# Wider range of second-block weight splits assigned to the pool engine instead of the vector engine

A Trainium2 kernel in raw Bass, reviewed for correctness before it was run.

## The reference

~~~python
import jax, jax.numpy as jnp
from jax import lax
import numpy as np
import math
D_MODEL = 1024
BATCH = 1
SEQ = 512
DEPTH = 1
EPS = 1e-6
CONV_WIDTH = D_MODEL
CONV_K = 3
GDN_HEADS = 8
GDN_DK = 128
GDN_DV = 128
GDN_CONV_K = 4
GDN_CHUNK = 64
GDN_QK = GDN_HEADS * GDN_DK
GDN_VW = GDN_HEADS * GDN_DV
D_FF = 256 * ((8 * D_MODEL // 3 + 255) // 256)
FFN_CONV_K = 3
IN_SPLITS = (CONV_WIDTH, CONV_WIDTH, CONV_WIDTH, GDN_QK, GDN_QK, GDN_VW, GDN_VW, GDN_HEADS, GDN_HEADS, D_MODEL, D_MODEL)
IN_WIDTH = sum(IN_SPLITS)
def _split_points():
    pts, acc = [], 0
    for w in IN_SPLITS[:-1]:
        acc += w
        pts.append(acc)
    return pts
def rmsnorm(x, g):
    xf = x.astype(jnp.float32)
    y = xf * lax.rsqrt(jnp.mean(xf * xf, axis=-1, keepdims=True) + EPS)
    return (y * g.astype(jnp.float32)).astype(x.dtype)
def l2norm(x):
    return x * lax.rsqrt(jnp.sum(x * x, axis=-1, keepdims=True) + EPS)
def causal_dwconv(x, w):
    K = w.shape[0]
    S = x.shape[1]
    xp = jnp.pad(x, ((0, 0), (K - 1, 0), (0, 0)))
    return sum(xp[:, j:j + S] * w[j] for j in range(K))
def short_conv_branch(bg, cg, xv, conv_w):
    return bg * causal_dwconv(cg * xv, conv_w)
def gated_delta_rule_chunked(q, k, v, g, beta):
    Bsz, S, H, dk = q.shape
    dv = v.shape[-1]
    C = GDN_CHUNK
    N = S // C
    def chunks(t):
        return t.reshape(Bsz, N, C, H, *t.shape[3:]).swapaxes(2, 3)
    q, k, v, g, beta = (chunks(t) for t in (q, k, v, g, beta))
    G = jnp.cumsum(g, axis=-1)
    tril = jnp.tril(jnp.ones((C, C), dtype=bool))
    strict = jnp.tril(jnp.ones((C, C), dtype=bool), -1)
    decay = jnp.exp(jnp.where(tril, G[..., :, None] - G[..., None, :], -jnp.inf))
    k_beta = k * beta[..., None]
    v_beta = v * beta[..., None]
    L = jnp.where(strict, jnp.einsum('bnhid,bnhjd->bnhij', k_beta, k) * decay, 0.0)
    eye = jnp.eye(C, dtype=q.dtype)
    rhs = jnp.concatenate([v_beta, k_beta * jnp.exp(G)[..., None]], axis=-1)
    sol = lax.linalg.triangular_solve(eye + L, rhs, left_side=True, lower=True)
    u, w = sol[..., :dv], sol[..., dv:]
    A_qk = jnp.einsum('bnhid,bnhjd->bnhij', q, k) * decay
    q_dec = q * jnp.exp(G)[..., None]
    G_last = G[..., -1:]
    k_dec = k * jnp.exp(G_last - G)[..., None]
    def step(state, inp):
        q_c, k_c, u_c, w_c, A_c, gl = inp
        v_new = u_c - jnp.einsum('bhcd,bhde->bhce', w_c, state)
        o = jnp.einsum('bhcd,bhde->bhce', q_c, state) + jnp.einsum('bhij,bhje->bhie', A_c, v_new)
        state = state * jnp.exp(gl)[..., None] + jnp.einsum('bhcd,bhce->bhde', k_c, v_new)
        return state, o
    xs = tuple(jnp.moveaxis(t, 1, 0) for t in (q_dec, k_dec, u, w, A_qk, G_last))
    state0 = jnp.zeros((Bsz, H, dk, dv), dtype=q.dtype)
    _, o = lax.scan(step, state0, xs)
    return o.transpose(1, 0, 3, 2, 4).reshape(Bsz, S, H, dv)
def gdn_branch(q, k, v, z, a, b, conv_w, A_log, dt_bias, norm_g):
    Bsz, S, _ = q.shape
    dtype = q.dtype
    f32 = jnp.float32
    qkv = jax.nn.silu(causal_dwconv(jnp.concatenate([q, k, v], axis=-1), conv_w))
    q, k, v = jnp.split(qkv, [GDN_QK, 2 * GDN_QK], axis=-1)
    q = l2norm(q.reshape(Bsz, S, GDN_HEADS, GDN_DK).astype(f32)) * (GDN_DK ** -0.5)
    k = l2norm(k.reshape(Bsz, S, GDN_HEADS, GDN_DK).astype(f32))
    v = v.reshape(Bsz, S, GDN_HEADS, GDN_DV).astype(f32)
    beta = jax.nn.sigmoid(b.astype(f32))
    g = -jnp.exp(A_log.astype(f32)) * jax.nn.softplus(a.astype(f32) + dt_bias.astype(f32))
    o = gated_delta_rule_chunked(q, k, v, g, beta)
    o = o * lax.rsqrt(jnp.mean(o * o, axis=-1, keepdims=True) + EPS) * norm_g.astype(f32)
    o = o * jax.nn.silu(z.reshape(Bsz, S, GDN_HEADS, GDN_DV).astype(f32))
    return o.reshape(Bsz, S, GDN_VW).astype(dtype)
def conv_ffn(h, w_up, conv_w, w_down):
    up = causal_dwconv(h @ w_up, conv_w)
    gate, val = jnp.split(up, [D_FF], axis=-1)
    return (jax.nn.silu(gate) * val) @ w_down
def first_inputs(seed: int = 0) -> dict:
    key = jax.random.key(seed)
    ks = jax.random.split(key, 16)
    f32 = jnp.float32
    nrm = lambda k, shape, scale: jax.random.normal(k, shape, f32) * scale
    x = jax.random.normal(ks[0], (BATCH, SEQ, D_MODEL), f32)
    norm_mix_g = 1.0 + nrm(ks[1], (DEPTH, D_MODEL), 0.02)
    w_in = nrm(ks[2], (DEPTH, D_MODEL, IN_WIDTH), D_MODEL ** -0.5)
    conv_a_w = nrm(ks[3], (DEPTH, CONV_K, CONV_WIDTH), CONV_K ** -0.5)
    gdn_conv_w = nrm(ks[4], (DEPTH, GDN_CONV_K, 2 * GDN_QK + GDN_VW), GDN_CONV_K ** -0.5)
    gdn_A_log = jnp.log(jax.random.uniform(ks[5], (DEPTH, GDN_HEADS), f32, 1.0, 16.0))
    dt = jnp.exp(jax.random.uniform(ks[6], (DEPTH, GDN_HEADS), f32, np.log(1e-3), np.log(1e-1)))
    gdn_dt_bias = dt + jnp.log(-jnp.expm1(-dt))
    gdn_norm_g = 1.0 + nrm(ks[7], (DEPTH, GDN_DV), 0.02)
    w_a_out = nrm(ks[8], (DEPTH, CONV_WIDTH, D_MODEL), CONV_WIDTH ** -0.5)
    w_b_out = nrm(ks[9], (DEPTH, GDN_VW, D_MODEL), GDN_VW ** -0.5)
    w_o = nrm(ks[10], (DEPTH, D_MODEL, D_MODEL), D_MODEL ** -0.5)
    norm_ffn_g = 1.0 + nrm(ks[11], (DEPTH, D_MODEL), 0.02)
    w_up = nrm(ks[12], (DEPTH, D_MODEL, 2 * D_FF), D_MODEL ** -0.5)
    ffn_conv_w = nrm(ks[13], (DEPTH, FFN_CONV_K, 2 * D_FF), FFN_CONV_K ** -0.5)
    w_down = nrm(ks[14], (DEPTH, D_FF, D_MODEL), D_FF ** -0.5)
    norm_final_g = 1.0 + nrm(ks[15], (D_MODEL,), 0.02)
    return {"x": x, "norm_mix_g": norm_mix_g, "w_in": w_in, "conv_a_w": conv_a_w,
            "gdn_conv_w": gdn_conv_w, "gdn_A_log": gdn_A_log, "gdn_dt_bias": gdn_dt_bias,
            "gdn_norm_g": gdn_norm_g, "w_a_out": w_a_out, "w_b_out": w_b_out, "w_o": w_o,
            "norm_ffn_g": norm_ffn_g, "w_up": w_up, "ffn_conv_w": ffn_conv_w, "w_down": w_down,
            "norm_final_g": norm_final_g}
def first_block(x, norm_mix_g, w_in, conv_a_w, gdn_conv_w, gdn_A_log, gdn_dt_bias, gdn_norm_g,
              w_a_out, w_b_out, w_o, norm_ffn_g, w_up, ffn_conv_w, w_down, norm_final_g):
    pts = _split_points()
    for l in range(DEPTH):
        h = rmsnorm(x, norm_mix_g[l])
        proj = h @ w_in[l]
        bg, cg, xv, q, k, v, z, a, b, ga, gb = jnp.split(proj, pts, axis=-1)
        y_a = short_conv_branch(bg, cg, xv, conv_a_w[l]) @ w_a_out[l]
        y_b = gdn_branch(q, k, v, z, a, b, gdn_conv_w[l], gdn_A_log[l], gdn_dt_bias[l],
                         gdn_norm_g[l]) @ w_b_out[l]
        mix = jax.nn.sigmoid(ga) * y_a + jax.nn.sigmoid(gb) * y_b
        x = x + mix @ w_o[l]
        h = rmsnorm(x, norm_ffn_g[l])
        x = x + conv_ffn(h, w_up[l], ffn_conv_w[l], w_down[l])
    return rmsnorm(x, norm_final_g)
CHUNK = 64
HEAD_DIM = 64
POOL_WINDOWS = (2, 4, 8, 16)
POOL_WIDTH = D_MODEL // 4
POOL_GROUP = POOL_WIDTH // len(POOL_WINDOWS)
DSA_WIDTH = 3 * D_MODEL // 8
DSA_HEADS = DSA_WIDTH // HEAD_DIM
FOX_WIDTH = 3 * D_MODEL // 8
FOX_HEADS = FOX_WIDTH // HEAD_DIM
MIX_WIDTH = POOL_WIDTH + DSA_WIDTH + FOX_WIDTH
IDX_HEADS = 8
IDX_DIM = 32
DSA_TOPK_MAX = 256
DSA_QBLOCK = 32
FOX_QBLOCK = 128
RMS_EPS = 1e-6
IN_SIZES = (
    POOL_WIDTH, POOL_WIDTH,
    DSA_WIDTH, DSA_WIDTH, DSA_WIDTH, DSA_WIDTH,
    IDX_HEADS * IDX_DIM, IDX_DIM, IDX_HEADS,
    FOX_WIDTH, FOX_WIDTH, FOX_WIDTH, FOX_WIDTH,
    FOX_HEADS,
)
IN_COLS = 2 * POOL_WIDTH + 4 * DSA_WIDTH + IDX_HEADS * IDX_DIM + IDX_DIM + IDX_HEADS + 4 * FOX_WIDTH + FOX_HEADS
def rmsnorm_2(x, g):
    xf = x.astype(jnp.float32)
    y = xf * lax.rsqrt(jnp.mean(xf * xf, axis=-1, keepdims=True) + RMS_EPS)
    return (y * g.astype(jnp.float32)).astype(x.dtype)
def split_columns(z):
    parts = []
    off = 0
    for n in IN_SIZES:
        parts.append(z[..., off:off + n])
        off += n
    return parts
def pool_mixer(v, w_grp, scale):
    B, L, _ = v.shape
    vf = v.astype(jnp.float32)
    cs = jnp.pad(jnp.cumsum(vf, axis=1), ((0, 0), (1, 0), (0, 0)))
    t = jnp.arange(L)
    outs = []
    for gi, w in enumerate(POOL_WINDOWS):
        sl = slice(gi * POOL_GROUP, (gi + 1) * POOL_GROUP)
        c = cs[:, :, sl]
        lo = jnp.maximum(t + 1 - w, 0)
        win_sum = c[:, t + 1] - c[:, lo]
        cnt = (t + 1 - lo).astype(jnp.float32)[None, :, None]
        outs.append(win_sum / cnt - vf[:, :, sl])
    p = jnp.stack(outs, axis=2).astype(v.dtype)
    y = jnp.einsum('blgc,gcd->blgd', p, w_grp).reshape(B, L, POOL_WIDTH)
    return y * scale
def dsa_mixer(q, k, v, iq, ik, iw, topk):
    B, L, H, dh = q.shape
    n_blocks = L // DSA_QBLOCK
    key_pos = jnp.arange(L)
    sm_scale = 1.0 / math.sqrt(dh)
    gather = jax.vmap(lambda arr, idx: arr[idx])
    def block(bi):
        start = bi * DSA_QBLOCK
        qb = lax.dynamic_slice_in_dim(q, start, DSA_QBLOCK, axis=1)
        iqb = lax.dynamic_slice_in_dim(iq, start, DSA_QBLOCK, axis=1)
        iwb = lax.dynamic_slice_in_dim(iw, start, DSA_QBLOCK, axis=1)
        qpos = start + jnp.arange(DSA_QBLOCK)
        limit = (qpos // CHUNK + 1) * CHUNK
        dots = jnp.einsum('bqhd,bsd->bqhs', iqb, ik).astype(jnp.float32)
        score = jnp.einsum('bqh,bqhs->bqs', iwb.astype(jnp.float32), jax.nn.relu(dots))
        admissible = key_pos[None, None, :] < limit[None, :, None]
        score = jnp.where(admissible, score, -jnp.inf)
        _, sel = lax.top_k(score, topk)
        valid = sel < limit[None, :, None]
        kg = gather(k, sel)
        vg = gather(v, sel)
        s = jnp.einsum('bqhd,bqkhd->bqhk', qb, kg).astype(jnp.float32) * sm_scale
        s = jnp.where(valid[:, :, None, :], s, -jnp.inf)
        p = jax.nn.softmax(s, axis=-1).astype(v.dtype)
        return jnp.einsum('bqhk,bqkhd->bqhd', p, vg)
    o = lax.map(block, jnp.arange(n_blocks))
    return jnp.transpose(o, (1, 0, 2, 3, 4)).reshape(B, L, H, dh)
def fox_mixer(q, k, v, log_f):
    B, L, H, dh = q.shape
    sm_scale = 1.0 / math.sqrt(dh)
    F = jnp.transpose(jnp.cumsum(log_f, axis=1), (0, 2, 1))
    outs = []
    for bi in range(L // FOX_QBLOCK):
        s0 = bi * FOX_QBLOCK
        e = s0 + FOX_QBLOCK
        s = jnp.einsum('bqhd,bkhd->bhqk', q[:, s0:e], k[:, :e]).astype(jnp.float32) * sm_scale
        s = s + F[:, :, s0:e, None] - F[:, :, None, :e]
        mask = jnp.arange(s0, e)[:, None] >= jnp.arange(e)[None, :]
        s = jnp.where(mask[None, None], s, -jnp.inf)
        p = jax.nn.softmax(s, axis=-1).astype(v.dtype)
        outs.append(jnp.einsum('bhqk,bkhd->bqhd', p, v[:, :e]))
    return jnp.concatenate(outs, axis=1)
def second_inputs(seed: int = 0) -> dict:
    key = jax.random.key(seed)
    ks = jax.random.split(key, 9)
    x = jax.random.normal(ks[0], (BATCH, SEQ, D_MODEL), jnp.float32)
    w_in = jax.random.normal(ks[1], (DEPTH, D_MODEL, IN_COLS), jnp.float32) * D_MODEL ** -0.5
    norm_g = 1.0 + 0.02 * jax.random.normal(ks[2], (DEPTH, D_MODEL), jnp.float32)
    pool_w = jax.random.normal(ks[3], (DEPTH, len(POOL_WINDOWS), POOL_GROUP, POOL_GROUP), jnp.float32) * POOL_GROUP ** -0.5
    pool_scale = 1.0 + 0.1 * jax.random.normal(ks[4], (DEPTH, POOL_WIDTH), jnp.float32)
    fox_bf = 3.0 + 0.5 * jax.random.normal(ks[5], (DEPTH, FOX_HEADS), jnp.float32)
    w_out = jax.random.normal(ks[6], (DEPTH, MIX_WIDTH, D_MODEL), jnp.float32) * MIX_WIDTH ** -0.5
    final_g = 1.0 + 0.02 * jax.random.normal(ks[7], (D_MODEL,), jnp.float32)
    return {'x': x, 'w_in': w_in, 'norm_g': norm_g, 'pool_w': pool_w, 'pool_scale': pool_scale,
            'fox_bf': fox_bf, 'w_out': w_out, 'final_g': final_g}
def second_block(x, w_in, norm_g, pool_w, pool_scale, fox_bf, w_out, final_g):
    B, L, _ = x.shape
    topk = min(DSA_TOPK_MAX, L // 4)
    idx_w_scale = IDX_HEADS ** -0.5
    for layer in range(DEPTH):
        h = rmsnorm_2(x, norm_g[layer])
        z = jnp.einsum('bld,dc->blc', h, w_in[layer])
        (pv, pg, dq, dk, dv, dg, iq, ik, iw, fq, fk, fv, fg, ff) = split_columns(z)
        a_out = pool_mixer(pv, pool_w[layer], pool_scale[layer]) * jax.nn.silu(pg)
        b_o = dsa_mixer(dq.reshape(B, L, DSA_HEADS, HEAD_DIM), dk.reshape(B, L, DSA_HEADS, HEAD_DIM),
                        dv.reshape(B, L, DSA_HEADS, HEAD_DIM), iq.reshape(B, L, IDX_HEADS, IDX_DIM),
                        ik, iw * idx_w_scale, topk)
        b_out = b_o.reshape(B, L, DSA_WIDTH) * jax.nn.silu(dg)
        log_f = jax.nn.log_sigmoid(ff.astype(jnp.float32) + fox_bf[layer].astype(jnp.float32))
        c_o = fox_mixer(fq.reshape(B, L, FOX_HEADS, HEAD_DIM), fk.reshape(B, L, FOX_HEADS, HEAD_DIM),
                        fv.reshape(B, L, FOX_HEADS, HEAD_DIM), log_f)
        c_out = c_o.reshape(B, L, FOX_WIDTH) * jax.nn.silu(fg)
        mixed = jnp.concatenate([a_out, b_out, c_out], axis=-1)
        x = x + jnp.einsum('blc,cd->bld', mixed, w_out[layer])
    return rmsnorm_2(x, final_g)
def setup_inputs(seed=0):
    out = dict(first_inputs(seed))
    for name, value in second_inputs(seed + 1).items():
        if name != "x":
            out[name + "_2"] = value
    return out
def reference(
    x, norm_mix_g, w_in, conv_a_w, gdn_conv_w, gdn_A_log, gdn_dt_bias, gdn_norm_g, w_a_out,
    w_b_out, w_o, norm_ffn_g, w_up, ffn_conv_w, w_down, norm_final_g, w_in_2, norm_g_2,
    pool_w_2, pool_scale_2, fox_bf_2, w_out_2, final_g_2,
):
    x = first_block(
        x, norm_mix_g, w_in, conv_a_w, gdn_conv_w, gdn_A_log, gdn_dt_bias, gdn_norm_g, w_a_out,
        w_b_out, w_o, norm_ffn_g, w_up, ffn_conv_w, w_down, norm_final_g,
    )
    return second_block(
        x, w_in_2, norm_g_2, pool_w_2, pool_scale_2, fox_bf_2, w_out_2, final_g_2,
    )
_drawn_inputs = setup_inputs
def setup_inputs(seed=0):
    import zlib
    import numpy as np
    out = dict(_drawn_inputs(seed))
    spreads = {}
    factors = {'gdn_norm_g': 7.622, 'norm_ffn_g': 3.721, 'norm_g_2': 5.373, 'final_g_2': 2.808}
    for name, (base, spread) in spreads.items():
        noise = np.random.default_rng([zlib.crc32(name.encode()), seed]).standard_normal(out[name].shape)
        drawn = base * np.exp(spread * noise) if base else spread * noise
        out[name] = __import__('jax').numpy.asarray(drawn.astype(out[name].dtype))
    for name, factor in factors.items():
        out[name] = (out[name] * factor).astype(out[name].dtype)
    return out
~~~

## The kernel before

This version passed the check below.

Parts that the change does not touch are left out, as marked.

~~~python
from contextlib import ExitStack
import concourse.bass as bass
from concourse import mybir
P = 128
F32 = mybir.dt.float32
F32R = mybir.dt.float32r
ALU = mybir.AluOpType
ACT = mybir.ActivationFunctionType
AX_X = mybir.AxisListType.X
ds = bass.ds
T = 512
TC = T // P
D = 1024
KD = D // P
HEADS = 8
FF = 2816
FB = FF // P
EPS = 1e-6
NEG = -1.0e30
A_BG, A_CG, A_XV, A_Q, A_K, A_V, A_Z = (i * D for i in range(7))
A_AB = 7 * D
A_GA = A_AB + 2 * HEADS
A_GB = A_GA + D
H_HI, H_LO = 0, KD
YA_HI, YA_LO = 2 * KD, 3 * KD
YB_HI, YB_LO = 4 * KD, 5 * KD
MIX_HI, MIX_LO = 2 * KD, 3 * KD
FF_CUT = (12, 10)
FF_HI, FF_LO = 2 * KD, 4 * KD
SLOTS_A = 4 * KD
C_G, C_NEGE, C_E, C_BETA, C_BKD, C_EL = (TC * i for i in range(6))
N_COL = 6 * TC
N_TAP = 3 * 4 + 3
R_MIX_G = 0
R_CONV_A = 8
R_CONV_G = 32
R_FFN_G = 128
R_CONV_F = 136
R_FIN_G = R_CONV_F + 3 * 2 * FB
R_G2 = R_FIN_G + 8
R_PSC = R_G2 + 8
R_GDN_G = R_PSC + 2
R_END = R_GDN_G + 1
PAR_DMAS = 13
HX = 6
GROUPS = HX
IDX_HEADS = 8
TOPK = 128
FILL, TAKEN = -3.0e38, -3.3e38
B_PV, B_PG, B_DQ, B_DK, B_DV, B_DG, B_IQ = 0, 256, 512, 896, 1280, 1664, 2048
B_IK, B_IW, B_FQ, B_FK, B_FV, B_FG, B_FF = 2304, 2336, 2344, 2728, 3112, 3496, 3880
B_END = B_FF + HX
SEL_AT = [P * c * (c + 1) // 2 for c in range(TC + 1)]
Z_UNITS = ([("thin", 0, 0), ("iq", 0, B_IQ), ("iq", 1, B_IQ + P)]
# ... lines 55 to 58 left out
W_ORDER = (5, 6, 7, 2, 3, 4, 0, 1)
MASKED = -3.0e38
# ... lines 61 to 68 left out
Z_READER = readers()
def reads_of(what):
    return [count for (name, _, _), (_, count) in zip(Z_UNITS, Z_READER) if name == what]
Q_READ, V_READ, G_READ, PV_READ, PG_READ = (reads_of(w) for w in ("q", "v", "g", "pv", "pg"))
# ... lines 73 to 118 left out
def hybrid_block_kernel(nc, x, norm_mix_g, w_in, conv_a_w, gdn_conv_w, gdn_A_log, gdn_dt_bias, gdn_norm_g,
                        w_a_out, w_b_out, w_o, norm_ffn_g, w_up, ffn_conv_w, w_down, norm_final_g,
                        w_in_2, norm_g_2, pool_w_2, pool_scale_2, fox_bf_2, w_out_2, final_g_2, out):
    with ExitStack() as ctx:
        def sb(name, shape, dt=F32):
            return ctx.enter_context(nc.sbuf_tensor(name, shape, dt))
        def sem(name):
            return ctx.enter_context(nc.semaphore(name))
# ... lines 127 to 140 left out
        KT = sb("KT", [P, TC, P])
        QT = sb("QT", [P, TC, P])
        dec = sb("dec", [P, TC, P])
        LT = sb("LT", [P, TC, P])
        AT = sb("AT", [P, TC, P])
# ... lines 146 to 148 left out
        S = sb("S", [P, P])
# ... lines 150 to 165 left out
        rows8 = sb("rows8", [P, 2 * HEADS + 6])
        ss = sb("ss", [P, 4, TC])
        rr = sb("rr", [P, 8, TC])
        mhalf = sb("mhalf", [P, 2 * TC])
        eps_one = sb("eps_one", [P, TC])
        eps_head = sb("eps_head", [P, TC])
        small = sb("small", [P, 80])
        ob = sb("ob", [P, TC, P])
        yb = Vt[:].rearrange("p c j -> p (c j)")
        guard = nc.sbuf_tensor("act_b", [P, 2 * KD, T], F32R)
        act_b = guard.__enter__()
        guard.__exit__(None, None, None)
        selb = sb("selb", [P, SEL_AT[TC]])
        pT = sb("pT", [P, TC, T])
        cbias = sb("cbias", [P, T])
        vraw = sb("vraw", [P, T])
        pw = sb("pw", [P, 2, P])
        gfin = sb("gfin", [P, D])
        wk = sb("wk", [P, D])
        frow = sb("frow", [HX, 2, T])
        outs = gate[:].rearrange("p (c a) t -> p c (a t)", c=TC)
        def slot(n):
            return act_a[:, n, :] if n < SLOTS_A else act_b[:, n - SLOTS_A, :]
        def flat(t):
            return t[:].rearrange("p c j -> p (c j)")
        def ring(g, what):
            return gate[:, 4 * (g % 2) + what, :]
        vt = (Kt, Vt)
        iq = (flat(KT), flat(QT))
        ikz = (flat(dec), flat(LT), flat(AT), flat(Ti))
        iwff = Ui
        relu = (flat(Yb), zs[:])
        prob = (qc[:], kc[:], flat(Yb), zs[:])
        sg = (vc, cx)
        ot = ca
        pvb = flat(KT)
        wins = ((flat(QT), flat(dec)), (flat(LT), flat(AT)))
        gb = ctx.enter_context(nc.psum_tensor("gb", [P, 4, T], F32))
        gd = ctx.enter_context(nc.psum_tensor("gd", [P, 4, T], F32))
        xin = gate[:].rearrange("p (c a) t -> p c (a t)", c=TC)
        prow = Kt[:].rearrange("p c j -> p (c j)")
        def wide(ap):
            return ap.unsqueeze(2).to_broadcast([P, TC, P])
        def over(ap):
            return ap.unsqueeze(1).to_broadcast([P, TC, P])
        def halved(ap, l, right=0):
            w = 2 << l
            v = ap.rearrange("p (b j) -> p b j", j=2 * w)
            return v[:, :, right * w:right * w + w]
        def bank(t):
            return t.rearrange("p (c j) -> p c j", c=TC)
        raw_landed = [sem(f"raw_landed{i}") for i in range(4)]
        hi_ready = sem("hi_ready")
        split_ready = sem("split_ready")
        unit_done = sem("unit_done")
        out_read = sem("out_read")
        x_landed = [sem(f"x_landed{i}") for i in range(KD // 2)]
        par_landed = sem("par_landed")
        prow_clear = sem("prow_clear")
        pool_order = sem("pool_order")
        dve_order = sem("dve_order")
        masks_ready = sem("masks_ready")
        x_turned = sem("x_turned")
        xT_ready = sem("xT_ready")
        par_turned = sem("par_turned")
        par_ready = sem("par_ready")
        xsq_ready = sem("xsq_ready")
        xsq_used = sem("xsq_used")
        xss_ready = sem("xss_ready")
        sq_added = sem("sq_added")
        xr_ready = sem("xr_ready")
        xrb_ready = sem("xrb_ready")
        xrb_kept = sem("xrb_kept")
        hn_ready = sem("hn_ready")
        hn_hi = sem("hn_hi")
        h_ready = sem("h_ready")
        ab_ready = sem("ab_ready")
        ab_turned = sem("ab_turned")
        abt_ready = sem("abt_ready")
        ab_exp = sem("ab_exp")
        ab_g = sem("ab_g")
        gcum_done = sem("gcum_done")
        gcum_sb = sem("gcum_sb")
        cols_exp = sem("cols_exp")
        taps_ready = sem("taps_ready")
        tap_first = sem("tap_first")
        conv_done = sem("conv_done")
        conv_silu = sem("conv_silu")
        z_ready = sem("z_ready")
        ga_ready = sem("ga_ready")
        cg_ready = sem("cg_ready")
        cg_copied = sem("cg_copied")
        ya_ready = sem("ya_ready")
        ya_hi = sem("ya_hi")
        ya_lo = sem("ya_lo")
        hc_ready = sem("hc_ready")
        kq_turned = sem("kq_turned")
        sq_ready = sem("sq_ready")
        ss_ready = sem("ss_ready")
        r_ready = sem("r_ready")
        gb_done = sem("gb_done")
        arg_ready = sem("arg_ready")
        dec_ready = sem("dec_ready")
        decb_ready = sem("decb_ready")
        tok_ready = sem("tok_ready")
        back_done = sem("back_done")
        kt_ready = sem("kt_ready")
        kk_done = sem("kk_done")
        lt_ready = sem("lt_ready")
        u_ready = sem("u_ready")
        u_turned = sem("u_turned")
        t_first = sem("t_first")
        t_ready = sem("t_ready")
        v_turned = sem("v_turned")
        vtok_ready = sem("vtok_ready")
        y_done = sem("y_done")
        ym_ready = sem("ym_ready")
        z_done = sem("z_done")
        vn_done = sem("vn_done")
        vn_ready = sem("vn_ready")
        vd_ready = sem("vd_ready")
        av_done = sem("av_done")
        su_done = sem("su_done")
        s_ready = sem("s_ready")
        ks_done = sem("ks_done")
        rhs_ready = sem("rhs_ready")
        qs_ready = sem("qs_ready")
        o_ready = sem("o_ready")
        osq_ready = sem("osq_ready")
        oss_ready = sem("oss_ready")
        or_ready = sem("or_ready")
        on_ready = sem("on_ready")
        o_turned = sem("o_turned")
        yb_ready = sem("yb_ready")
        yb_hi = sem("yb_hi")
        yb_lo = sem("yb_lo")
        gb_tanh = sem("gb_tanh")
        mix_ready = sem("mix_ready")
        mix_hi = sem("mix_hi")
        mix_lo = sem("mix_lo")
        xT_norm = sem("xT_norm")
        up_first = sem("up_first")
        up_conv = sem("up_conv")
        up_silu = sem("up_silu")
        up_ready = sem("up_ready")
        up_hi = sem("up_hi")
        up_lo = sem("up_lo")
        iw_extra = sem("iw_extra")
        late_landed = sem("late_landed")
        late_clear = sem("late_clear")
        pads_ready = sem("pads_ready")
        z_read = sem("z_read")
        z_read_v = sem("z_read_v")
        iw_turned = sem("iw_turned")
        iw_split = sem("iw_split")
        f_exp = sem("f_exp")
        f_ready = sem("f_ready")
        f_cum = sem("f_cum")
        f_tok = sem("f_tok")
        f_turned = sem("f_turned")
        f_rows = sem("f_rows")
        f_put = [sem(f"f_put{g}") for g in range(3)]
        score_done = sem("score_done")
        relu_ready = sem("relu_ready")
        relu_used = sem("relu_used")
        sel_ready = sem("sel_ready")
        v_turn_done = sem("v_turn_done")
        v_ready = sem("v_ready")
        s_done = sem("s_done")
        max_ready = sem("max_ready")
        exp_ready = sem("exp_ready")
        p_ready = sem("p_ready")
        p_turned = sem("p_turned")
        pT_ready = sem("pT_ready")
        pv_done = sem("pv_done")
        ot_ready = sem("ot_ready")
        m_hi = sem("m_hi")
        m_lo = sem("m_lo")
        win_ready = sem("win_ready")
        pool_done = sem("pool_done")
        tile_done = sem("tile_done")
        osq = sem("osq")
        orr = sem("orr")
        outs_ready = sem("outs_ready")
        out_sent = sem("out_sent")
        def blocks(w):
            return w[0].rearrange("(k p) n -> p k n", p=P)
        w_in_v, w_a_v, w_b_v, w_o_v = blocks(w_in), blocks(w_a_out), blocks(w_b_out), blocks(w_o)
        w_up_v, w_dn_v = blocks(w_up), blocks(w_down)
        N_AB = 0
        N_B = 1
        N_C1 = N_B + 8 * HEADS
        N_C2 = N_C1 + KD
        N_D = N_C2 + 2 * KD
        N_UP = [N_D + KD, 0]
        N_DN = [N_UP[0] + 2 * FF_CUT[0], 0]
        N_UP[1] = N_DN[0] + 2 * KD
        N_DN[1] = N_UP[1] + 2 * FF_CUT[1]
        N_Z = N_DN[1] + 2 * KD
        N_W = N_Z + len(Z_UNITS)
        POOL_SPLITS = range(N_Z + 9, N_Z + 20)
        plan = schedule()
        R_C2 = KD
        R_D = R_C2 + KD
        R_UP = [R_D + KD, R_D + KD + FF_CUT[0] + KD]
        R_DN = [R_UP[0] + FF_CUT[0], R_UP[1] + FF_CUT[1]]
        B_COLS = (A_Q, A_K, A_V, A_CG, A_XV, A_BG, A_GA, A_Z)
        block = ctx.enter_context(nc.Block())
        @block.sync
        def _(sp):
            def load(n, i, src, k=KD):
                if not isinstance(n, int) or n >= 4:
                    sp.wait_ge(split_ready, n - 3)
                dst = raw[:, i % 4, 0:k * P].rearrange("p (k n) -> p k n", k=k)
                sp.dma_start(dst, src).then_inc(raw_landed[i % 4], 16)
            xv = x[0].rearrange("(c p) d -> p c d", p=P)
            for i in range(KD // 2):
                cols = slice(2 * P * i, 2 * P * (i + 1))
                sp.dma_start(xin[:, :, cols], xv[:, :, cols]).then_inc(x_landed[i], 16)
            sp.wait_ge(prow_clear, 1)
            r = 0
            for src, n in ((norm_mix_g[0], 8), (conv_a_w[0].rearrange("k c -> (k c)"), 24),
                           (gdn_conv_w[0].rearrange("k c -> (k c)"), 96), (norm_ffn_g[0], 8),
                           (ffn_conv_w[0].rearrange("k c -> (k c)"), 3 * 2 * FB), (norm_final_g, 8), (norm_g_2[0], 8),
                           (pool_scale_2[0], 2), (gdn_norm_g[0], 1)):
                v = src.rearrange("(r p) -> r p", p=P)
                done = 0
                while done < n:
                    m = min(n - done, P - r % P)
                    sp.dma_start(prow[r % P:r % P + m, r // P * P:r // P * P + P],
                                 v[done:done + m, :]).then_inc(par_landed, 16)
                    r, done = r + m, done + m
            assert r == R_END
            for src, at, n in ((gdn_A_log, 0, 8), (gdn_dt_bias, 8, 8), (fox_bf_2, 16, 6)):
                sp.dma_start(rows8[:, at:at + n], src.to_broadcast([P, n])).then_inc(par_landed, 16)
            load(N_AB, N_AB, w_in_v[:, :, A_AB:A_AB + P])
            past = sp.alloc_register("column")
            sp.reg_mov(past, 3 * P)
            def column(less):
                return ds(sp.snap(past) + less, P)
            def head_loads(h):
                for s in range(8):
                    load(N_B + 8 * h + s, N_B + s, w_in_v[:, :, column(B_COLS[s] - 3 * P)])
                sp.reg_add(past, past, P)
            head_loads(0)
            with sp.Fori(1, HEADS) as h:
                head_loads(h)
            for j in range(KD):
                load(N_C1 + j, N_C1 + j, w_a_v[:, :, j * P:j * P + P])
            sp.reg_mov(past, 3 * P)
            with sp.Fori(0, KD // 2) as i:
                for q in range(2):
                    for s, w, c in ((0, w_in_v, A_GB), (1, w_b_v, 0)):
                        load(N_C2 + 4 * i + 2 * q + s, N_C2 + 2 * q + s, w[:, :, column(c + q * P - 3 * P)])
                sp.reg_add(past, past, 2 * P)
            with sp.Fori(0, KD // 4) as i:
                for s in range(4):
                    load(N_D + 4 * i + s, N_D + s, w_o_v[:, :, ds(i * (4 * P) + s * P, P)])
            for f in range(2):
                with sp.Fori(0, FF_CUT[f] // 2) as i:
                    for q in range(2):
                        for s in range(2):
                            c = s * FF + (f * FF_CUT[0] + q) * P
                            load(N_UP[f] + 4 * i + 2 * q + s, N_UP[f] + 2 * q + s,
                                 w_up_v[:, :, ds(i * (2 * P) + c, P)])
                kh = FF_CUT[f] // 2
                with sp.Fori(0, KD // 2) as i:
                    for q in range(2):
                        for s in range(2):
                            k0 = f * FF_CUT[0] + s * kh
                            load(N_DN[f] + 4 * i + 2 * q + s, N_DN[f] + 2 * q + s,
                                 w_dn_v[:, k0:k0 + kh, ds(i * (2 * P) + q * P, P)], kh)
            w2 = w_in_2[0].rearrange("(k p) n -> p k n", p=P)
            for u, (what, g, c) in enumerate(Z_UNITS):
                n = N_Z + u
                if what == "thin":
                    sp.wait_ge(split_ready, n - 3)
                    dst = raw[:, n % 4, :].rearrange("p (k n) -> p k n", k=KD)
                    sp.dma_start(dst[:, :, 64:P], w2[:, :, B_END - 64:B_END]).then_inc(iw_extra, 16)
                    sp.wait_ge(iw_extra, 16)
                    sp.dma_start(dst[:, :, 0:64], w2[:, :, B_IK:B_IK + 64]).then_inc(raw_landed[n % 4], 16)
                else:
                    load(n, n, w2[:, :, c:c + P])
                if u == 6:
                    sp.wait_ge(late_clear, 1)
                    for i in range(4):
                        r = 64 * (i % 2)
                        sp.dma_start(pw[r:r + 64, i // 2, r:r + 64], pool_w_2[0, i]).then_inc(late_landed, 16)
                    sp.dma_start(gfin[:], final_g_2.rearrange("(a n) -> a n", a=1).to_broadcast([P, D])).then_inc(
                        late_landed, 16)
            for i, k in enumerate(W_ORDER):
                n = N_W + i
                sp.wait_ge(split_ready, n - 3)
                sp.dma_start(raw[:, n % 4, :], w_out_2[0, k * P:k * P + P, :]).then_inc(raw_landed[n % 4], 16)
            for c in range(TC):
                sp.wait_ge(outs_ready, c + 1)
                sp.dma_start(out[0, c * P:c * P + P, :], outs[:, c, :]).then_inc(out_sent, 16)
            sp.wait_ge(out_sent, 16 * TC)
        @block.tensor
        def _(pe):
            def unit(n, i, b, k0, rhs_hi, rhs_lo, kn=KD, first=True, last=True, parts=1, ready=None, high=None):
                pe.wait_ge(split_ready, n + 1)
                todo = []
                for k in range(kn):
                    hi = whi[:, i % 2, k * P:k * P + P]
                    lo = wlo[:, i % 2, k * P:k * P + P]
                    a, c = slot(rhs_hi + k0 + k), slot(rhs_lo + k0 + k)
                    todo += [(hi, a), (lo, a), (hi, c)]
                each = len(todo) // parts
                for m, (l, r) in enumerate(todo):
                    if high and m % 3 == 0:
                        pe.wait_ge(high[0], high[1] + m // 3 + 1)
                    if ready and m % 3 == (2 if high else 0):
                        pe.wait_ge(ready[0], ready[1] + m // 3 + 1)
                    ins = pe.matmul(gb[:, b, :], l, r, start=(first and m == 0), stop=(last and m == len(todo) - 1))
                    if m == len(todo) - 1:
                        ins.then_inc(unit_done, 1)
                    if (m + 1) % each == 0:
                        yield
            def whole(*a, **k):
                for _ in unit(*a, **k):
                    pass
            def norm_sum(squares, start, stop, b=0):
                return pe.matmul(gd[:, b, :], ones[:], squares, start=start, stop=stop)
            def norm_spread(norm, banks=(1,)):
                pe.wait_ge(xr_ready, norm + 1)
                for i, b in enumerate(banks):
                    for c in range(TC):
                        ins = pe.matmul(gd[:, b, c * P:c * P + P], rr[:, 4 + i, c:c + 1].to_broadcast([P, P]), ident[:],
                                        start=True, stop=True)
                ins.then_inc(xrb_ready, 1)
            pe.wait_ge(masks_ready, 1)
            for k in range(KD):
                if k % 2 == 0:
                    pe.wait_ge(x_landed[k // 2], 16)
                if k >= 2:
                    pe.wait_ge(xT_ready, k - 1)
                for c in range(TC):
                    ins = pe.transpose(gd[:, 2 + k % 2, c * P:c * P + P], xin[:, c, k * P:k * P + P], ident[:])
                ins.then_inc(x_turned, 1)
                if k == 1:
                    pe.wait_ge(masks_ready, 2)
                if k:
                    pe.wait_ge(xsq_ready, k)
                    norm_sum((cx, ca)[(k - 1) % 2][:], k == 1, False).then_inc(xsq_used, 1)
            pe.wait_ge(par_landed, 16 * PAR_DMAS)
            for r in range((R_END + P - 1) // P):
                m = min(P, R_END - r * P)
                ins = pe.transpose(gd[:, 1, r * P:r * P + m], prow[0:m, r * P:r * P + P], ident[0:m, 0:m])
            ins.then_inc(par_turned, 1)
            pe.wait_ge(xsq_ready, KD)
            norm_sum(ca[:], False, True).then_inc(xsq_used, 1)
            pe.wait_ge(par_ready, 1)
            norm_spread(0)
            whole(N_AB, N_AB, 3, 0, H_HI, H_LO, ready=(h_ready, 0), high=(hn_hi, 0))
            whole(N_B, N_B, 0, 0, H_HI, H_LO)
            pe.wait_ge(ab_ready, 1)
            for c in range(TC):
                ins = pe.transpose(gd[:, 0, c * P:c * P + P], Yb[:, c, :], ident[:])
            ins.then_inc(ab_turned, 1)
            def step(g, h):
                if g == 0:
                    pe.wait_ge(conv_silu, 3 * h + 2)
                    for c in range(TC):
                        ins = pe.transpose(gd[:, 0, c * P:c * P + P], kc[:, c * P:c * P + P], ident[:])
                    ins.then_inc(kq_turned, 1)
                    for c in range(TC):
                        ins = pe.transpose(gd[:, 1, c * P:c * P + P], qc[:, c * P:c * P + P], ident[:])
                    ins.then_inc(kq_turned, 1)
                elif g == 1:
                    pe.wait_ge(hc_ready, h + 1)
                    for c in range(TC):
                        ins = pe.matmul(gd[:, 3, c * P:c * P + P], hc[:, C_G + c:C_G + c + 1].to_broadcast([P, P]),
                                        ident[:], start=True, stop=True)
                    ins.then_inc(gb_done, 1)
                elif g == 3:
                    for i, src in ((0, Kt), (1, Yb)):
                        pe.wait_ge(tok_ready, 2 * h + 1 + i)
                        for c in range(TC):
                            ins = pe.transpose(gd[:, i, c * P:c * P + P], src[:, c, :], ident[:])
                        ins.then_inc(back_done, 1)
                elif g == 4:
                    pe.wait_ge(kt_ready, 2 * h + 1)
                    if not (isinstance(h, int) and h == 0):
                        pe.wait_ge(yb_ready, h)
                    for c in range(TC):
                        ins = pe.matmul(gd[:, 2, c * P:c * P + P], KT[:, c, :], KT[:, c, :], start=True, stop=True)
                    ins.then_inc(kk_done, 1)
                    pe.wait_ge(kt_ready, 2 * h + 2)
                    pe.wait_ge(arg_ready, h + 1)
                    for c in range(TC):
                        ins = pe.matmul(gd[:, 3, c * P:c * P + P], KT[:, c, :], QT[:, c, :], start=True, stop=True)
                    ins.then_inc(kk_done, 1)
                elif g == 33:
                    pe.wait_ge(conv_silu, 3 * h + 3)
                    pe.wait_ge(t_ready, 5 * h + 5)
                    for c in range(TC):
                        ins = pe.transpose(gd[:, 1, c * P:c * P + P], vc[:, c * P:c * P + P], ident[:])
                    ins.then_inc(v_turned, 1)
                elif g == 6:
                    pe.wait_ge(u_ready, 7 * h + 1)
# ... lines 567 to 788 left out
            for u in range(len(Z_UNITS)):
# ... lines 790 to 792 left out
                if u == 1:
                    pe.wait_ge(pads_ready, 1)
                p = unit(N_Z + u, N_Z + u, u % 4, 0, H_HI, H_LO, parts=4,
                         ready=(h_ready, 2 * KD) if u == 0 else None, high=(hn_hi, 2 * KD) if u == 0 else None)
                for m in range(4):
# ... lines 798 to 833 left out
        def _(sc):
# ... lines 835 to 1026 left out
            def z_out(u):
                what, g, _ = Z_UNITS[u]
                src = gb[:, u % 4, :]
                sc.wait_ge(unit_done, N_Z + u + 1)
                if what == "thin":
                    for i in range(4):
# ... lines 1033 to 1113 left out
            for u in range(len(Z_UNITS)):
                n = N_Z + u + 1
                if u:
                    split(n, n)
# ... lines 1118 to 1137 left out
        def _(dve):
            own = Steps(dve, dve_order)
            link = own.link
            def split(n, i, k=KD):
                if isinstance(n, int) and n in POOL_SPLITS:
                    return
                dve.wait_ge(hi_ready, n + 1)
                if isinstance(n, int) and n - 1 in POOL_SPLITS:
                    dve.wait_ge(split_ready, n)
                dve.tensor_tensor(wlo[:, i % 2, 0:k * P], raw[:, i % 4, 0:k * P],
# ... lines 1148 to 1520 left out
            def z_out(u):
                what, g, _ = Z_UNITS[u]
                if what == "k":
                    dve.wait_ge(unit_done, N_Z + u + 1)
                    if g >= 2:
                        dve.wait_ge(s_done, TC * 2 * (g - 1))
# ... lines 1527 to 1560 left out
            for u in range(len(Z_UNITS)):
                if u:
                    split(N_Z + u + 1, N_Z + u + 1)
                for m in range(4):
                    if m == 1 and u:
# ... lines 1566 to 1581 left out
        def _(pool):
# ... lines 1583 to 1682 left out
            for k in range(KD):
                pool.wait_ge(hn_ready, 2 * KD + k + 1)
                link(pool.tensor_scalar(xT[:, k, :], xT[:, k, :], par[:, R_FIN_G + k:R_FIN_G + k + 1], None, ALU.mult))
                pool.tensor_tensor(xT[:, k, :], xT[:, k, :], flat(Vt), ALU.mult).then_inc(xT_norm, 1)
            pool.wait_ge(split_ready, POOL_SPLITS[0])
            for n in POOL_SPLITS:
                if n == POOL_SPLITS[3]:
                    pool.wait_ge(s_done, TC * 2)
                    decay_rows(2)
# ... lines 1692 to 1698 left out
_INS = ["x", "norm_mix_g", "w_in", "conv_a_w", "gdn_conv_w", "gdn_A_log", "gdn_dt_bias", "gdn_norm_g", "w_a_out",
        "w_b_out", "w_o", "norm_ffn_g", "w_up", "ffn_conv_w", "w_down", "norm_final_g", "w_in_2", "norm_g_2",
        "pool_w_2", "pool_scale_2", "fox_bf_2", "w_out_2", "final_g_2"]
def kernel(**inputs):
# ... lines 1703 to 1708 left out
    for name in _INS:
        a = _np.ascontiguousarray(inputs[name])
        arrays[f"in_{name}_dram"] = a
        args.append(nc.dram_tensor(f"in_{name}_dram", a.shape, _mybir.dt.from_np(a.dtype), kind="ExternalInput").ap())
    args.append(nc.dram_tensor("out_0_dram", (1, T, D), F32, kind="ExternalOutput").ap())
# ... lines 1714 to 1717 left out
~~~

## The change

Each weight block is split into a high part and a low remainder, and the remainder is normally computed on the vector engine. During the second block's input projection the vector engine also carries other work, so a run of these remainders is handed to the pool engine through `POOL_SPLITS`. The change starts that run three units earlier, at `N_Z + 6`, so that units 6, 7 and 8 also leave the vector engine. The hand-over conditions are written in terms of `POOL_SPLITS` and follow the new range.

~~~diff
--- before.py
+++ after.py
@@ -362,9 +362,9 @@
         N_UP[1] = N_DN[0] + 2 * KD
         N_DN[1] = N_UP[1] + 2 * FF_CUT[1]
         N_Z = N_DN[1] + 2 * KD
         N_W = N_Z + len(Z_UNITS)
-        POOL_SPLITS = range(N_Z + 9, N_Z + 20)
+        POOL_SPLITS = range(N_Z + 6, N_Z + 20)
         plan = schedule()
         R_C2 = KD
         R_D = R_C2 + KD
         R_UP = [R_D + KD, R_D + KD + FF_CUT[0] + KD]
~~~

## The check

The check is the build for the chip, then a run in the instruction-level simulator with its race detector on. The run must end, and the outputs must be finite and agree with the reference within bounds. The ways it can end:

A. it passes
B. a data race: two accesses to the same memory (SBUF, PSUM or DRAM) that nothing orders, a PSUM bank conflict among them
C. a semaphore race: a wait that different increments can meet, or an increment or clear that is not ordered with a wait and can change what the wait sees
D. deadlock or hang: instructions wait on each other for ever, whether the build finds the cycle, the simulator stops, or the run times out
E. NaN or inf turns up in an output or on the way
F. wrong values: finite, but they differ from the reference by more than the check allows
G. a read of memory that was never written or still holds another tile's data, or an access out of bounds
H. the build refuses the kernel: no space, an operand or instruction that the hardware rules do not allow, or a check of the builder such as low-precision accumulation
I. the chip stops the program with an error

## The review, before the run

The edit changes one range, but `POOL_SPLITS` is used in five ways: the vector engine's skip test, its hand-back wait, the pool's entry wait, the pool's loop, and the position of `decay_rows(2)` through `POOL_SPLITS[3]`.

**Counts on `split_ready`.** The vector engine now returns early for n = N_Z+6..N_Z+19, and the pool loop covers the same 14 values. Assuming one increment per trip in the hidden loop tail, as before, the total is unchanged. On entry, `pool.wait_ge(split_ready, POOL_SPLITS[0])` asks for N_Z+6, which the vector engine supplies with units up to N_Z+5. The hand-back, `if ... n - 1 in POOL_SPLITS: dve.wait_ge(split_ready, n)`, still fires only at N_Z+20. The two writers of the semaphore stay ordered.

**`raw`, `whi`, `wlo`.** `load` waits for `split_ready` at n-3 before refilling a `raw` slot. The tensor engine waits for n+1 before it reads `wlo`. The pool already handled units 9 to 19 this way, so three more units add no new reuse pattern. Shapes, dtypes and arithmetic are the same subtraction on another engine. No PSUM operand reaches the pool.

**Lost waits on the vector engine.** Its `hi_ready` waits for units 6, 7 and 8 disappear. A hidden vector access could have been ordered by them incidentally. Nothing visible depends on that, so it is a small risk.

**The wait inside the pool loop.** This place deserves the least trust:

`if n == POOL_SPLITS[3]: pool.wait_ge(s_done, TC * 2); decay_rows(2)`

The index is relative to the start of the range. Before, `POOL_SPLITS[3]` was N_Z+12; now it is N_Z+9. The pool must therefore see `s_done >= 8` before it can make the low part of unit 9, where previously this gated unit 12.

`s_done` appears to be incremented by the tensor engine once per score tile. Eight is two heads times four row tiles, which is all of group 0. The vector engine's `dve.wait_ge(s_done, TC * 2 * (g - 1))` for `k` with g >= 2 confirms eight tiles per group.

The tensor engine runs in program order. Each unit begins with `pe.wait_ge(split_ready, n + 1)`, and the attention steps are interleaved among its four parts by `plan`. If the eighth score of group 0 is placed at or after the start of unit 9, a cycle closes. The tensor engine waits at unit 9 for `split_ready >= N_Z+10`, the pool waits at split 9 for `s_done >= 8`, and the remaining scores sit behind the tensor engine's wait. No other engine makes split 9, because the vector engine returns early for it.

**Where the eighth score falls.** `schedule()` is hidden, so this is inferred. Units 0 to 2 are thin, iq and iq. Four units per group (q, k, v, g) would put group 0 at 3 to 6, group 1 at 7 to 10 and group 2 at 11 to 14.

Index scoring uses `relu = (flat(Yb), zs[:])`, which are also `prob[2]` and `prob[3]`, so attention probably follows it, around unit 7. Six groups give 48 tiles. From unit 7 to unit 30 there are 24 units, so an even pace is two tiles per unit. Group 0 then finishes in unit 10.

At that pace only about four scores exist when unit 9 starts, so the wait for eight cannot be met. The old place, split 12, comes just after unit 10 and is safe. The ring reuse `4 * (g % 2) + what` also fits group 0 being consumed while group 1 is projected.

A schedule with one tile per quarter from unit 7 would reach eight at the end of unit 8 and would barely pass. That is the main way out. The old version's pass proves only that eight scores come before unit 12.

**Other checks.** `decay_rows(2)` still runs after group 0's scores, so moving it earlier does not permit an early overwrite. The `late_clear` wait at u == 6 lies on the SP queue and is unchanged. No allocation changes.

Chances: A 0.23, B 0.04, C 0.02, D 0.67, E 0.01, F 0.01, G 0.01, H 0.01, I 0.00.

Forecast: D.

## The result

The version deadlocked.

~~~text
DeadlockException: Deadlock detected!
simulate(): machine quiescent with 25 timeline(s) still parked — deadlock:
  core 0 I-2983: parked on DeviceAcquire { device: Engine { engine: PE, component: WAIT_STAGE }, role: OTHER, parts: DeviceParts { mask: 65535, mode: 0 } }
  core 0 I-2983: parked on SemWait { wait: SyncWait { sync_type: semaphore, id: 105, ant_name: Some("split_ready"), wait_mode: sem_ge_imm, wait_value: Some(183), wait_reg: None }, receive_overhead_ns: 29 }
  core 0 I-2984: parked on DeviceAcquire { device: Engine { engine: PE, component: WAIT_STAGE }, role: OTHER, parts: DeviceParts { mask: 65535, mode: 0 } }
  core 0 I-2985: parked on DeviceAcquire { device: Engine { engine: PE, component: WAIT_STAGE }, role: OTHER, parts: DeviceParts { mask: 65535, mode: 0 } }
  core 0 I-2986: parked on DeviceAcquire { device: Engine { engine: PE, component: WAIT_STAGE }, role: OTHER, parts: DeviceParts { mask: 65535, mode: 0 } }
  core 0 I-2987: parked on DeviceAcquire { device: Engine { engine: PE, component: WAIT_STAGE }, role: OTHER, parts: DeviceParts { mask: 65535, mode: 0 } }
  core 0 I-2988: parked on DeviceAcquire { device: Engine { engine: PE, component: WAIT_STAGE }, role: OTHER, parts: DeviceParts { mask: 65535, mode: 0 } }
  core 0 I-2990: parked on DeviceAcquire { device: Engine { engine: PE, component: WAIT_STAGE }, role: OTHER, parts: DeviceParts { mask: 65535, mode: 0 } }
  core 0 I-5224: parked on SemWait { wait: SyncWait { sync_type: semaphore, id: 229, ant_name: Some("p_turned"), wait_mode: sem_ge_imm, wait_value: Some(5), wait_reg: None }, receive_overhead_ns: 4 }
  core 0 I-533: parked on SemWait { wait: SyncWait { sync_type: semaphore, id: 105, ant_name: Some("split_ready"), wait_mode: sem_ge_imm, wait_value: Some(183), wait_reg: None }, receive_overhead_ns: 0 }
  core 0 I-7063: parked on SemWait { wait: SyncWait { sync_type: semaphore, id: 225, ant_name: Some("s_done"), wait_mode: sem_ge_imm, wait_value: Some(7), wait_reg: None }, receive_overhead_ns: 7 }
  core 0 I-7065: parked on DeviceAcquire { device: Engine { engine: DVE, component: WAIT_STAGE }, role: OTHER, parts: DeviceParts { mask: 65535, mode: 0 } }
  core 0 I-7067: parked on DeviceAcquire { device: Engine { engine: DVE, component: WAIT_STAGE }, role: OTHER, parts: DeviceParts { mask: 65535, mode: 0 } }
  core 0 I-7068: parked on DeviceAcquire { device: Engine { engine: DVE, component: WAIT_STAGE }, role: OTHER, parts: DeviceParts { mask: 65535, mode: 0 } }
[cut]
~~~

## The repair

A later version passed the same check. Against the failing version:

~~~diff
--- before.py
+++ after.py
@@ -357,19 +357,19 @@
         N_C1 = N_B + 8 * HEADS
         N_C2 = N_C1 + KD
         N_D = N_C2 + 2 * KD
         N_UP = [N_D + KD, 0]
         N_DN = [N_UP[0] + 2 * FF_CUT[0], 0]
         N_UP[1] = N_DN[0] + 2 * KD
         N_DN[1] = N_UP[1] + 2 * FF_CUT[1]
         N_Z = N_DN[1] + 2 * KD
         N_W = N_Z + len(Z_UNITS)
-        POOL_SPLITS = range(N_Z + 6, N_Z + 20)
+        POOL_SPLITS = range(N_Z + 9, N_Z + 31)
         plan = schedule()
         R_C2 = KD
         R_D = R_C2 + KD
         R_UP = [R_D + KD, R_D + KD + FF_CUT[0] + KD]
         R_DN = [R_UP[0] + FF_CUT[0], R_UP[1] + FF_CUT[1]]
         B_COLS = (A_Q, A_K, A_V, A_CG, A_XV, A_BG, A_GA, A_Z)
         block = ctx.enter_context(nc.Block())
         @block.sync
         def _(sp):
~~~

## Why

The faulty pair is the changed line `POOL_SPLITS = range(N_Z + 6, N_Z + 20)` and a line the diff does not touch, `if n == POOL_SPLITS[3]: pool.wait_ge(s_done, TC * 2)`. The subscript counts from the start of the range. Moving the start three units earlier also moved this wait three units earlier.

**Numbers.** With `KD = 8`, `HEADS = 8` and `FF_CUT = (12, 10)`:

- `N_C1` = 65, `N_C2` = 73, `N_D` = 89.
- `N_UP[0]` = 97, `N_DN[0]` = 121, `N_UP[1]` = 137, `N_DN[1]` = 157, `N_Z` = 173.

`POOL_SPLITS[3]` was `N_Z + 12` = 185 and became `N_Z + 9` = 182. The wait asks for `TC * 2` = 8.

**Order on the pool.** The pool makes splits 179, 180 and 181. At n = 182 its code has the wait for `s_done >= 8` first, then `decay_rows(2)`. Split 182 itself lies in the omitted lines, presumably after both.

**Order on the tensor engine.** Unit 182 begins with `pe.wait_ge(split_ready, n + 1)`, which is `split_ready >= 183`. The seventh and eighth increments of `s_done` come later in its program.

So the tensor engine waits for the pool's split 182. The pool waits for scores that stand behind the tensor engine's wait. The vector engine cannot help, because its `split` returns early for every n in `POOL_SPLITS`.

**The message agrees.**

- An instruction listed among the PE wait-stage entries is parked on `split_ready` with `wait_value: Some(183)`, which is exactly unit 182.
- The tensor engine has passed unit 181, which needs 182, so the semaphore stands at 182.
- A second waiter at 183 fits the SP queue's `sp.wait_ge(split_ready, n - 3)` for load 186. Its engine is not printed.
- Another instruction is parked on `s_done` with `wait_value: Some(7)`. At most six scores have therefore been counted, and the pool's eight is out of reach.

**Repair.** The part that matters is the start going back to `N_Z + 9`. `POOL_SPLITS[3]` is then 185 again. The version before shows that eight scores are counted before the tensor engine needs split 185. This cures the cycle rather than silencing the check, because split 182 no longer depends on later scores.

The new end, `N_Z + 31`, changes neither `POOL_SPLITS[0]` nor `POOL_SPLITS[3]`. It gives more splits to the pool and moves the hand-back. The version before passed with the old end, so the new end has nothing to do with this fault.

A change that keeps units 6 to 8 on the pool would be to write `if n == N_Z + 12:` in place of the subscript (not run).

**Not settled.** The pool's own parked line is not in the printed part of the list, so its wait is read from the code. `schedule()`, the lines that raise `s_done` and the pool loop's remaining lines are omitted; that the tensor engine raises `s_done` is inferred. The runs place the eighth score after the wait of unit 182 and before that of unit 185, no more closely. No run with a start of `N_Z + 7` or `N_Z + 8` is shown.

## On a chip

The kernel would hang on a chip too: the code makes the tensor engine and the pool wait on each other's semaphores, and no timing can change that. The Trainium skill's "Debugging Trainium Hangs" lists an unsatisfiable set of semaphore waits as a cause of kernel hangs, which the runtime reports as a timeout or as status 1204. No chip run is shown.

## The review in hindsight

The review was right, in the letter and in the cycle. The deciding step was to treat `POOL_SPLITS[3]` as a position relative to the range and compute both values: "Before, `POOL_SPLITS[3]` was N_Z+12; now it is N_Z+9." From there it named both waits and noted that the vector engine returns early for split 9, so no other engine could supply it. The parked wait for 183 is the one it predicted, `split_ready >= N_Z+10`.

The position of the eighth score was an estimate, and the review marked it as inferred. Its even pace of two tiles per unit gave "only about four scores" at the start of unit 9. The run shows that the count was below seven. The conclusion needed fewer than eight, so a different pace would not have changed it unless it reached eight by then. `schedule()`, which would have settled this, is among the omitted lines.

## What to carry to other kernels

When the bounds of a range change, look up every use of that range, including subscripts into it: an index such as `[3]` moves with the start, and any wait keyed to it moves too. For each moved wait, find which engine raises the semaphore, and check that this engine can reach the increment without first needing what the waiter has yet to produce. When work is handed from one engine to another, check also whether any other engine can still supply it while the new owner waits.
